# A change to a kernel

A Trainium2 kernel in Tile for eight cores. Each change is traced through the code before it is run; then its result is given, and at the end why.

## The inputs

From the reference program:

~~~python
D_MODEL = 1024
BATCH = 1
SEQ = 256
DEPTH = 2
CHUNK = 64
QBLK = 128
EPS = 1e-6
A_HEADS = 8
A_HEAD_DIM = 64
A_WIDTH = A_HEADS * A_HEAD_DIM
A_DECAY_LORA = 64
A_AAA_LORA = 64
A_GATE_LORA = 128
A_GN_EPS = 64e-5
A_DECAY_SCALE = 0.6065306597126334
A_SHIFT_COLS = 3 * A_WIDTH + A_DECAY_LORA + A_AAA_LORA + A_GATE_LORA
A_SPLIT_POINTS = (A_WIDTH, 2 * A_WIDTH, 3 * A_WIDTH, 3 * A_WIDTH + A_DECAY_LORA,
                  3 * A_WIDTH + A_DECAY_LORA + A_AAA_LORA)
B_HEADS = 8
B_HEAD_DIM = 64
B_WIDTH = B_HEADS * B_HEAD_DIM
C_HEADS = 4
C_QK_DIM = 64
C_V_DIM = 2 * C_QK_DIM
C_QK_COLS = C_HEADS * 2 * C_QK_DIM
C_WIDTH = C_HEADS * C_V_DIM
ROPE_THETA = 500000.0
C_ROT_DIMS = C_QK_DIM // 4
N_BRANCHES = 3
D_FF = 2816
CONV_WIDTH = 3
GROUP_POINTS = (A_SHIFT_COLS,
                A_SHIFT_COLS + 3 * B_WIDTH,
                A_SHIFT_COLS + 3 * B_WIDTH + 2 * C_QK_COLS + C_WIDTH)
IN_COLS = GROUP_POINTS[2] + N_BRANCHES * D_MODEL
def setup_float32(seed: int = 0) -> dict:
    key = jax.random.key(0)
    ks = iter(jax.random.split(key, 40))
    nrm = lambda shape, scale: scale * jax.random.normal(next(ks), shape, jnp.float32)
    L, D = DEPTH, D_MODEL
    return {
        'x': nrm((BATCH, SEQ, D), 1.0),
        'norm_mix_g': 1.0 + nrm((L, D), 0.02),
        'norm_ffn_g': 1.0 + nrm((L, D), 0.02),
        'w_in': nrm((L, D, IN_COLS), D ** -0.5),
        'rwkv_mu': jax.random.uniform(next(ks), (L, A_SHIFT_COLS), jnp.float32),
        'rwkv_w0': nrm((L, A_WIDTH), 0.5),
        'rwkv_w_up': nrm((L, A_DECAY_LORA, A_WIDTH), 0.5 * A_DECAY_LORA ** -0.5),
        'rwkv_a0': nrm((L, A_WIDTH), 0.5),
        'rwkv_a_up': nrm((L, A_AAA_LORA, A_WIDTH), 0.5 * A_AAA_LORA ** -0.5),
        'rwkv_g_up': nrm((L, A_GATE_LORA, A_WIDTH), A_GATE_LORA ** -0.5),
        'rwkv_k_k': 0.85 + nrm((L, A_WIDTH), 0.05),
        'rwkv_k_a': 1.0 + nrm((L, A_WIDTH), 0.05),
        'rwkv_r_k': nrm((L, A_HEADS, A_HEAD_DIM), 0.1),
        'rwkv_ln_w': 1.0 + nrm((L, A_WIDTH), 0.02),
        'rwkv_ln_b': nrm((L, A_WIDTH), 0.02),
        'diff_lambda': nrm((L, 4, C_QK_DIM), 0.1),
        'diff_subln_g': 1.0 + nrm((L, C_V_DIM), 0.02),
        'w_branch_a': nrm((L, A_WIDTH, D), A_WIDTH ** -0.5),
        'w_branch_b': nrm((L, B_WIDTH, D), B_WIDTH ** -0.5),
        'w_branch_c': nrm((L, C_WIDTH, D), C_WIDTH ** -0.5),
        'w_out': nrm((L, D, D), D ** -0.5),
        'ffn_w_up': nrm((L, D, 2 * D_FF), D ** -0.5),
        'ffn_conv_w': nrm((L, CONV_WIDTH, 2 * D_FF), CONV_WIDTH ** -0.5),
        'ffn_conv_b': nrm((L, 2 * D_FF), 0.02),
        'ffn_w_down': nrm((L, D_FF, D), D_FF ** -0.5),
        'norm_final_g': 1.0 + nrm((D,), 0.02),
    }
def setup_float32(seed=0):
    import zlib
    import numpy as np
    out = dict(_drawn_inputs(seed))
    spreads = {}
    factors = {'norm_ffn_g': 2.879,
     'rwkv_k_k': 8.0,
     'rwkv_ln_w': 7.148,
     'rwkv_ln_b': 6.401,
     'diff_lambda': 5.249,
     'diff_subln_g': 4.801,
     'ffn_conv_b': 2.954,
     'norm_final_g': 2.794}
    for name, (base, spread) in spreads.items():
        noise = np.random.default_rng([zlib.crc32(name.encode()), seed]).standard_normal(out[name].shape)
        drawn = base * np.exp(spread * noise) if base else spread * noise
        out[name] = __import__('jax').numpy.asarray(drawn.astype(out[name].dtype))
    for name, factor in factors.items():
        out[name] = (out[name] * factor).astype(out[name].dtype)
    return out
def setup_inputs():
    return {k: jnp.asarray(v).astype(jnp.bfloat16) for k, v in setup_float32(0).items()}
~~~

## The kernel

This version passes the check below. Parts that the changes do not touch are left out, as marked.

~~~python
from contextlib import ExitStack
import numpy as np
import ml_dtypes
import concourse.bass as bass
from concourse import mybir
F32 = mybir.dt.float32
BF = mybir.dt.bfloat16
ACTF = mybir.ActivationFunctionType
ALU = mybir.AluOpType
AX = mybir.AxisListType
ALL = ("core_a", "core_b", "hbm")
L = 2
KAP = 0.6065306597126334 / 2.0
NEG = -1.0e30
# ... lines 15 to 23 left out
def _consts():
    i = np.arange(128)
    eye = (i[:, None] == i[None, :]).astype(np.float32)
    ge = (i[:, None] >= i[None, :]).astype(np.float32)
    lt = (i[:, None] < i[None, :]).astype(np.float32)
    le = (i[:, None] <= i[None, :]).astype(np.float32)
    mid = (i <= 63).astype(np.float32)[:, None]
    cum = np.concatenate([le - mid, lt - mid], axis=1)
    rope = np.zeros((128, 128), np.float32)
    for m in range(2):
        for d in range(8):
            rope[m * 64 + d + 8, m * 64 + d] = -1.0
            rope[m * 64 + d, m * 64 + d + 8] = 1.0
# ... lines 37 to 40 left out
    for m in range(2):
        for b in range(2):
            cs[m * 64 + b * 8:m * 64 + b * 8 + 8] = np.cos(ang)
            sn[m * 64 + b * 8:m * 64 + b * 8 + 8] = np.sin(ang)
    rs_ = np.arange(128)
    rl = np.arange(256)
    negb = NEG * np.concatenate([((127 - rs_)[None, :] >= i[:, None]), ((255 - rl)[None, :] >= 128 + i[:, None])], axis=1).astype(np.float32)
    parts = [("eye", eye), ("ones", np.ones((128, 128), np.float32)), ("cum", cum), ("mar", np.concatenate([lt, le], axis=1)),
             ("rope", rope), ("cos", cs), ("sin", sn), ("negb", negb)]
# ... lines 50 to 54 left out
    tab = np.concatenate([a for _, a in parts], axis=1).astype(ml_dtypes.bfloat16)
    per = []
    for r in range(8):
# ... lines 58 to 61 left out
        per.append(np.concatenate([msk, cs[:, h * 128:h * 128 + 128], sn[:, h * 128:h * 128 + 128]], axis=1))
    per = np.stack(per).astype(ml_dtypes.bfloat16)
    return off, tab, per
# ... lines 65 to 68 left out
        pp = es.enter_context(tc.psum_pool(name="pp", bufs=1))
        _body(tc, nc, ins, outs[0], sb, pp, es)
def _body(tc, nc, ins, out, sb, pp, es):
    V, S, G, T, SP = nc.vector, nc.scalar, nc.gpsimd, nc.tensor, nc.sync
# ... lines 73 to 78 left out
    thalf = T.partition_id() % 2
    vhalf = V.partition_id() % 2
# ... lines 81 to 84 left out
    def sbt(shape, dt, name):
        cnt[0] += 1
        nb = int(np.prod(shape[1:])) * (4 if dt == F32 else 2)
        if name in ("xt", "xg0", "xsc", "of"):
            return sb.tile(shape, dt, name=f"{name}_{cnt[0]}", tag="big", bufs=3)
        if inlayer[0]:
            return sb.tile(shape, dt, name=f"{name}_{cnt[0]}", tag=name, bufs=NB.get(name, 1))
        return sb.tile(shape, dt, name=f"{name}_{cnt[0]}")
    alt = {"pj": 0, "pa": 0, "px": 0, "pb": 0}
    def ps(tag, shape=None, dt=F32):
        cnt[0] += 1
        shape = shape or [128, 256]
        full = [128, 512] if dt == F32 else [128, 1024]
        if tag in alt:
            alt[tag] ^= 1
            tag = f"{tag}{alt[tag]}"
        t = pp.tile(full, dt, name=f"{tag}_{cnt[0]}", tag=tag, bufs=1)
        n = int(np.prod(shape[1:]))
        v = t[0:shape[0], 0:n]
        if len(shape) == 3:
            v = v.rearrange("p (a b) -> p a b", a=shape[1])
        return v
    def mm(o, l, r, start, stop, **kw):
        return T.matmul(o, lhsT=l, rhs=r, start=start, stop=stop, **kw)
    NT = tab_np.shape[1]
    eye = sbt([128, 128], BF, "eye")
# ... lines 111 to 113 left out
    per = sbt([128, 512], BF, "per")
    def C(n):
        o, w = off[n]
        return tab[:, o:o + w]
    groups = {
# ... lines 119 to 126 left out
        "ck": (704, 128, 3840, "c"),
# ... lines 128 to 135 left out
    for l in range(L):
# ... lines 137 to 144 left out
        ws.append(w)
# ... lines 146 to 153 left out
    def load_win(l, names):
        src = ins["w_in"][l]
        for n in names:
# ... lines 157 to 159 left out
            elif mul == "c":
                sl = src[:, bass.ds(chead * 128 + base, wd)]
            else:
                sl = src[:, bass.ds(pid * mul + base, wd)]
# ... lines 164 to 171 left out
    def load_up(l, gs=(0, 1)):
        for g in gs:
            dma(out=ws[l].up[:, :, 352 * g:352 * g + 352],
                in_=ins["ffn_w_up"][l][:, bass.ds(pid * 352 + 2816 * g, 352)].rearrange("(k p) c -> p k c", p=128))
# ... lines 176 to 184 left out
    wup = sbt([128, L, 64], BF, "wup")
    aup = sbt([128, L, 64], BF, "aup")
    gup = sbt([128, L, 64], BF, "gup")
    lnw = sbt([128, L, 64], BF, "lnw")
    lnb = sbt([128, L, 64], BF, "lnb")
    dlam = sbt([128, L, 4, 64], BF, "dlam")
# ... lines 191 to 193 left out
    SP.dma_start(out=eye[:], in_=tab_d[:, 0:128])
    for tb in range(2):
        SP.dma_start(out=xt[:, tb, :], in_=ins["x"][0, tb * 128:(tb + 1) * 128, :])
    S.dma_start(out=prow[0:8, :], in_=ins["norm_mix_g"][0].rearrange("(k p) -> k p", p=128))
    for l in range(L):
        S.dma_start(out=prow[8 + 2 * l:10 + 2 * l, :], in_=ins["rwkv_mu"][l, 1536:1792].rearrange("(w c) -> w c", w=2))
    V.memset(wup[:], 0.0)
    G.dma_start(out=p64[:, 0:192].rearrange("l (g c) -> l g c", g=3),
                in_=ins["rwkv_mu"][:, 0:1536].rearrange("l (g c) -> l g c", g=3)[:, :, bass.ds(gpid * 64, 64)])
# ... lines 203 to 208 left out
    e1 = off["rope"][0]
    load_win(0, ("dd", "k", "r"))
    SP.dma_start(out=tab[:, 128:e1], in_=tab_d[:, 128:e1])
    load_win(0, ("ck", "cq"))
    SP.dma_start(out=tab[:, e1:], in_=tab_d[:, e1:])
    load_win(0, ("v", "qb", "kb", "vb", "cv"))
    SP.dma_start(out=per[:], in_=per_d[bass.ds(pid, 1), :, :].rearrange("o p c -> (o p) c"))
# ... lines 216 to 219 left out
    SP.dma_start(out=prow2[0:1, :], in_=ins["norm_mix_g"][1:2, bass.ds(pid * 128, 128)])
# ... lines 221 to 224 left out
    SP.dma_start(out=crow[0:6, :].rearrange("r (g c) -> r g c", g=2),
                 in_=ins["ffn_conv_w"][:, :, :].rearrange("l j (g c) -> (l j) g c", g=2)[:, :, bass.ds(pid * 352, 352)])
    SP.dma_start(out=crow[6:8, :].rearrange("r (g c) -> r g c", g=2),
                 in_=ins["ffn_conv_b"][:, :].rearrange("l (g c) -> l g c", g=2)[:, :, bass.ds(pid * 352, 352)])
    SP.dma_start(out=xsl[:], in_=ins["x"][0, :, bass.ds(pid * 128, 128)].rearrange("(b p) d -> p b d", p=128))
# ... lines 230 to 236 left out
    for n, shp in (("PB", [128, 256]), ("PK", [128, 256]), ("kq", [128, 256]), ("tdw", [128, 256]), ("th", [128, 2, 128]),
                   ("aum", [128, L, 2, 128]), ("PAR", [128, 2, 2, 128]),
                   ("ZT", [128, 128]), ("kBp", [128, 256]), ("rkk", [128, 256]), ("qr2", [128, 2, 128])):
# ... lines 240 to 255 left out
    fst = sbt([128, 1], F32, "fst")
    V.memset(fst[:], 0.0)
    vtz = sbt([128, 2, 128], BF, "vtz")
    V.memset(vtz[:], 0.0)
    md = [sbt([128, 4, 2, 128], BF, f"md{l}") for l in range(L)]
    for l in range(L):
# ... lines 262 to 264 left out
    for n, shp, dt in (("BC", [128, 8, 256], BF), ("A", [128, 8, 128], BF), ("M", [128, 8, 256], BF), ("X1", [128, 8, 256], BF),
# ... lines 266 to 268 left out
        dests.append(exs[n][:])
    exs["F0"], exs["F1"] = exs["BC"], exs["M"]
    cc = es.enter_context(tc.collective(replica_groups=[list(range(8))], shared_outs=dests, sems=14 * L))
# ... lines 272 to 280 left out
    def tr_small(dst, src, n):
        T.transpose(dst, src, eye[0:n, 0:n])
# ... lines 283 to 288 left out
        S.activation(out=dact[0:64, 0:1], in_=src[0:64], func=func)
# ... lines 290 to 298 left out
    for tb in range(2):
        S.activation(out=junk[:], in_=xt[:, tb, :], func=ACTF.Square, accum_out=ss0[:, tb:tb + 1])
    for k in range(8):
        p = ps(("px", "pb")[k % 2], [128, 256], BF)
        for tb in range(2):
            T.transpose(p[:, tb * 128:(tb + 1) * 128], xt[:, tb, k * 128:(k + 1) * 128], eye[:])
        V.tensor_scalar(out=xg0[:, k, :], in0=p, scalar1=pcol[:, k:k + 1], scalar2=None, op0=ALU.mult)
# ... lines 306 to 315 left out
    V.tensor_scalar(out=omu[:], in0=pcol[:, 14:18], scalar1=-1.0, scalar2=1.0, op0=ALU.mult, op1=ALU.add)
    okr = sbt([128, 4], F32, "okr")
    V.tensor_scalar(out=okr[:, 0:2], in0=p64c[:, 0:2], scalar1=-1.0, scalar2=1.0, op0=ALU.mult, op1=ALU.add)
    V.tensor_scalar(out=okr[0:64, 2:4], in0=p64c[0:64, 2:4], scalar1=-1.0, scalar2=1.0, op0=ALU.mult, op1=ALU.add)
# ... lines 320 to 328 left out
    def build_md(l, E, idx):
        for i in idx:
            n = 64 if i == 2 else 128
            for j in range(2):
                sc = mucol(l, i, j)
                if E is S:
                    S.activation(out=md[l][0:n, i, j, 0:n], in_=eye[0:n, 0:n], func=ACTF.Copy, scale=sc[0:n])
                else:
                    E.tensor_scalar(out=md[l][0:n, i, j, 0:n], in0=eye[0:n, 0:n], scalar1=sc[0:n], scalar2=None, op0=ALU.mult)
# ... lines 338 to 341 left out
    der = sbt([64, 5, L], F32, "der")
    V.tensor_scalar(out=der[:, 0, :], in0=p64c[0:64, 6:8], scalar1=-1.0, scalar2=None, op0=ALU.mult)
    V.tensor_scalar(out=der[:, 1, :], in0=p64c[0:64, 6:8], scalar1=0.5, scalar2=None, op0=ALU.mult)
    V.tensor_scalar(out=der[:, 2, :], in0=p64c[0:64, 4:6], scalar1=0.5, scalar2=None, op0=ALU.mult)
    V.tensor_scalar(out=der[:, 3, :], in0=p64c[0:64, 8:10], scalar1=0.5, scalar2=None, op0=ALU.mult)
    V.tensor_scalar(out=der[:, 4, :], in0=p64c[0:64, 8:10], scalar1=-0.5, scalar2=1.0, op0=ALU.mult, op1=ALU.add)
    rkc = sbt([128, L], BF, "rkc")
# ... lines 349 to 351 left out
    def make_rs(ss):
        ve = sbt([128, 2], F32, "ve0")
        V.tensor_scalar(out=ve[:], in0=ss, scalar1=1.0 / 1024.0, scalar2=1e-6, op0=ALU.mult, op1=ALU.add)
        vr = sbt([128, 2], F32, "vr0")
        G.tensor_tensor(out=vr[:], in0=ve[:], in1=mhalf[:], op=ALU.pow)
        return vr
# ... lines 358 to 360 left out
    def bc_rs(vr, name, bank="pb"):
        dgr = sbt([128, 2, 128], F32, "dgr")
        for tb in range(2):
            V.tensor_scalar(out=dgr[:, tb, :], in0=eye[:], scalar1=vr[:, tb:tb + 1], scalar2=None, op0=ALU.mult)
        p = ps(bank)
        T.matmul(p, lhsT=onesf[:], rhs=dgr[:].rearrange("p a b -> p (a b)"), start=True, stop=True)
        rs = sbt([128, 256], F32, name)
        S.copy(rs[:], p)
        return rs
    ssn = ss0
    guh = sbt([128, L, 64], BF, "guh")
    nlam, subgs = [], []
    subg = sbt([128, L], F32, "subg")
    nl = sbt([128, L], F32, "nl")
    pr = sbt([128, 2 * L, 64], F32, "pr")
    lsm = sbt([128, 2 * L], F32, "lsm")
    lex = sbt([128, L, 2], F32, "lex")
    def lam_pool():
        G.tensor_scalar(out=guh[:], in0=gup[:], scalar1=0.5, scalar2=None, op0=ALU.mult)
        d4 = dlam[:].rearrange("p l a c -> p (l a) c")
        G.tensor_tensor(out=pr[:], in0=d4[:, 0:4 * L:2, :], in1=d4[:, 1:4 * L:2, :], op=ALU.mult)
    def lam_pe():
        ppr2 = ps("pj0", [128, 6], BF)
        tr_small(ppr2, prow2[:, :], 6)
        V.tensor_copy(pcol[:, 8:14], ppr2)
    def lam_sum():
        V.tensor_reduce(out=lsm[:], in_=pr[:], axis=AX.X, op=ALU.add)
        S.activation(out=lex[:].rearrange("p l a -> p (l a)"), in_=lsm[:], func=ACTF.Exp)
    def lam_fin():
        V.tensor_tensor(out=nl[:], in0=lex[:, :, 1], in1=lex[:, :, 0], op=ALU.subtract)
        for l in range(L):
            linit = 0.8 - 0.6 * float(np.exp(-0.3 * l))
            V.tensor_scalar(out=nl[:, l:l + 1], in0=nl[:, l:l + 1], scalar1=-linit, scalar2=None, op0=ALU.add)
            V.tensor_scalar(out=subg[:, l:l + 1], in0=pcol[:, 12 + l:13 + l], scalar1=1.0 - linit, scalar2=None, op0=ALU.mult)
            nlam.append(nl[:, l:l + 1])
            subgs.append(subg[:, l:l + 1])
    def late_setup():
        xs = sbt([128, 256], F32, "xs")
        p = ps("pb", [128, 256], BF)
        for tb in range(2):
            T.transpose(p[:, tb * 128:(tb + 1) * 128], xsl[:, tb, :], eye[:])
        S.copy(xs[:], p)
        gfh = sbt([128, L], F32, "gfh")
# ... lines 404 to 409 left out
        for g in range(2):
            S.copy(cw[:, 3 * g:3 * g + 2, :], pc[:, 3 * g:3 * g + 2, :])
            S.copy(cw[0:96, 3 * g + 2, :], pc[0:96, 3 * g + 2, :])
        return xs, gfh, cw
    def dg_list(l):
        def one(j, t):
            fw = FT[t % 3][1]
            return lambda: V.tensor_scalar(out=dg[0:fw, j, t, 0:fw], in0=eye[0:fw, 0:fw], scalar1=cw[0:fw, t, l * 3 + j:l * 3 + j + 1], scalar2=None,
# ... lines 418 to 421 left out
    xall = xg0
    xs = None
    for l in range(L):
        w = ws[l]
        PAR, PB, PK, kq, tdw, ZT, th = [padded[n] for n in ("PAR", "PB", "PK", "kq", "tdw", "ZT", "th")]
        v2 = lambda t: t.rearrange("p (c t) -> p c t", c=2)
        lt, le, ml = C("mar")[:, 0:128], C("mar")[:, 128:256], None
        bc2 = lambda t: t.unsqueeze(1).to_broadcast([128, 2, 128])
# ... lines 430 to 438 left out
                return True
            return f
        def proj(c, pt, rhs, n=None):
            n = n or (lambda k: rhs[:, k, :])
            return [pmm(pt, w.win[:, k, c:c + 128], n(k), k == 0, k == 7) for k in range(8)]
        def run(fs):
            for f in fs:
                f()
        def mixmm(o, idx, b):
            mm(o, md[l][:, idx, 0, :], b[:, 0:256], True, False)
            mm(o, md[l][:, idx, 1, :], b[:, 1:257], False, True)
        def vbproj(c, pt):
            return [pmm(pt, xall[:, k, c * 128:(c + 1) * 128], w.win[:, k, 832:1024], k == 0, k == 7) for k in range(8)]
        if True:
            b0, b1, b2, b3 = mixbuf
            kBp, qr_, rkk = padded["kBp"], padded["qr2"], padded["rkk"]
            qB = b2
            pp0 = ps("pj0")
            pp1 = ps("pj1")
            def projh(c, pt, h):
                return [pmm(pt[:, HS[h]], w.win[:, k, c:c + 128], xall[:, k, HS[h]], k == 0, k == 7) for k in range(8)]
            fdd = projh(128, pp0, 0) + projh(0, pp1, 0) + projh(128, pp0, 1) + projh(0, pp1, 1)
            run(fdd[0:1])
            if l > 0:
                hold[0] = lastmm[0]
                load_win(l, ("cq", "v", "qb", "kb", "vb", "cv", "ga", "gb", "gc"))
                load_br(l)
                load_up(l)
            run(fdd[1:32])
            vr = make_rs(ssn[:])
            dgr = sbt([128, 2, 128], F32, "dgr")
            prs = ps("pb1")
            for tb in range(2):
                V.tensor_scalar(out=dgr[:, tb, :], in0=eye[:], scalar1=vr[:, tb:tb + 1], scalar2=None, op0=ALU.mult)
                mm(prs[:, HS[tb]], onesf[:], dgr[:, tb, :], True, True)
            rs = sbt([128, 256], F32, "rs")
            if l == 0:
# ... lines 476 to 485 stand in the diff
            for j in range(2):
                mm(paa, aum[:, l, j, :], b0[:, j:j + 256], j == 0, j == 1)
            S.activation(out=tdw[0:64, :], in_=pdw[0:64, :], func=ACTF.Tanh)
            tha = sbt([64, 256], BF, "tha")
# ... lines 490 to 496 stand in the diff
            S.activation(out=th[:, :, 0:64], in_=pz, func=ACTF.Tanh, scale=0.5)
# ... lines 498 to 508 stand in the diff
            km = sbt([64, 256], BF, "km")
            V.tensor_scalar(out=km[:], in0=tha[:], scalar1=der[:, 3, l:l + 1], scalar2=der[:, 4, l:l + 1], op0=ALU.mult, op1=ALU.add)
            ab = sbt([64, 256], BF, "ab")
            V.tensor_tensor(out=ab[:], in0=pk[0:64, :], in1=a1[:], op=ALU.mult)
            E1 = sbt([64, 256], BF, "E1")
            E1i = sbt([64, 256], BF, "E1i")
            E2 = sbt([64, 256], BF, "E2")
            S.activation(out=v2(E1i[:]), in_=pcum[:, :, 0:128], func=ACTF.Exp, scale=KAP)
            S.activation(out=v2(E2[:]), in_=pcum[:, :, 128:256], func=ACTF.Exp, scale=-KAP)
            S.activation(out=v2(E1[:]), in_=pcum[:, :, 0:128], func=ACTF.Exp, scale=-KAP)
            fd0 = sbt([64, 1], F32, "fd0")
            S.copy(fd0[:], pcum[:, 0, 127:128])
            pn = ps("pa1", [128, 2])
            for c in range(2):
                mm(pn[:, c:c + 1], kq[:, c * 128:(c + 1) * 128], C("ones")[:, 0:1], True, True)
            V.tensor_tensor(out=PB[0:64, :], in0=ab[:], in1=E1i[:], op=ALU.mult)
            V.scalar_tensor_tensor(out=PAR[0:64, :, 0, :], in0=v2(pk[0:64, :]), scalar=der[:, 0, l:l + 1], in1=v2(E2[:]), op0=ALU.mult, op1=ALU.mult)
            pvk = ps("pj1", [128, 2, 256])
# ... lines 527 to 553 stand in the diff
            G.tensor_tensor(out=raq[:], in0=cqs[:], in1=per[:, 256:384], op=ALU.mult)
            for k in range(6, 8):
                G.tensor_tensor(out=xsc[:, k, :], in0=xall[:, k, :], in1=rs[:], op=ALU.mult)
            plc0 = ps("pa1", [128, 128], BF)
            plc1 = ps("pj0", [128, 128], BF)
# ... lines 559 to 567 stand in the diff
            mm(prq, C("rope"), cqs[:], True, True)
            fd = sbt([64, 1], F32, "fd")
# ... lines 570 to 577 stand in the diff
                mm(pq[:, 1, :], P[c], Pt[c], True, True)
                if i < 5:
                    mm(pq[:, 0, :], Pt[c], P[c], True, True)
                sq[c] = pq
            def evac(i, c):
                nq = sbt([128, 2, 128], BF, "nq")
                ev = V.tensor_copy if c == 0 else S.copy
                if i < 5:
                    ev(nq[:], sq[c])
                else:
                    ev(nq[:, 1, :], sq[c][:, 1, :])
                P[c], Pt[c] = nq[:, 0, :], nq[:, 1, :]
            Ts = [None]
            def tcopy():
                t_ = sbt([128, 2, 128], BF, "Ts")
                S.copy(t_[:], Tp)
                Ts[0] = t_
            def tmul():
                for c in range(2):
                    mm(Tp[:, c, :], P[c], Ts[0][:, c, :], False, True, skip_group_check=True)
            square(0, 0)
            square(0, 1)
# ... lines 600 to 617 stand in the diff
                G.tensor_tensor(out=qr_[m * 64:(m + 1) * 64, m, :], in0=raq[m * 64:(m + 1) * 64, :], in1=rbq[m * 64:(m + 1) * 64, :], op=ALU.add)
# ... lines 619 to 632 stand in the diff
            V.tensor_tensor(out=PK[0:64, :], in0=kp[:], in1=E1i[:], op=ALU.mult)
            V.tensor_tensor(out=kBp[64:128, ::-1], in0=pqk[64:128, :], in1=rs[64:128, :], op=ALU.mult)
            pv = ps("px0", [128, 2, 64])
            for c in range(2):
                for j in range(2):
                    mm(pv[:, c, :], b2[:, c * 128 + j:c * 128 + j + 128], md[l][:, 2, j, 0:64], j == 0, j == 1)
            square(3, 0)
            square(3, 1)
            tmul()
            vt = vtz[:, :, 0:64]
            S.copy(vt, pv)
            p2 = ps("px1", [128, 2, 128])
            for c in range(2):
                mm(p2[:, c, :], PK[:, c * 128:(c + 1) * 128], PAR[:, c, 0, :], True, True)
            pcs = ps("pb0", [128, 2, 256])
# ... lines 648 to 653 stand in the diff
            LMK = sbt([128, 2, 128], BF, "LMK")
            V.tensor_tensor(out=LMK[:], in0=p2, in1=bc2(lt), op=ALU.mult)
            square(4, 0)
            square(4, 1)
            tmul()
# ... lines 659 to 672 stand in the diff
            mm(pR[:, 128:192], PAR[:, 1, 0, :], eye[:, 0:64], True, True)
            Rs = sbt([128, 192], BF, "Rs")
            square(5, 0)
# ... lines 676 to 682 stand in the diff
            for c in range(2):
                mm(p2r[:, 2 + c, :], PB[:, c * 128:(c + 1) * 128], PAR[:, c, 1, :], True, True)
            if l == 0:
                lam_sum()
# ... lines 687 to 762 stand in the diff
            V.tensor_scalar(out=om[:, 1:386], in0=omt[:, 1:386], scalar1=-0.5, scalar2=0.5, op0=ALU.mult, op1=ALU.add)
# ... lines 764 to 790 stand in the diff
            G.tensor_tensor(out=vsr[:], in0=s3[:], in1=mhalf[:, 0:1], op=ALU.pow)
            ABt = sbt([128, 3, 128], BF, "ABt")
            V.tensor_tensor(out=ABt[:, 0, ::-1], in0=Rb[:, 0:128], in1=Rb[:, 1:129], op=ALU.subtract)
            V.tensor_tensor(out=ABt[:, 1:3, :].rearrange("p a b -> p (a b)")[:, ::-1], in0=Rb[:, 129:385], in1=Rb[:, 130:386], op=ALU.subtract)
            for c in range(2):
                V.bn_aggr(out=mv[:, c, :], in_=st6[:, c, :])
            ve = sbt([128, 2], F32, "ve")
# ... lines 798 to 819 stand in the diff
            pay_i = V.tensor_scalar(out=payb[:, 0:128], in0=pyc, scalar1=subgs[l], scalar2=None, op0=ALU.mult)
            w1 = sbt([128, 2, 64], F32, "w1")
            b1_ = sbt([128, 2, 64], F32, "b1")
            for c in range(2):
                V.scalar_tensor_tensor(out=b1_[:, c, :], in0=vt[:, c, :], scalar=gb_[:, c, 64:65], in1=lnb[:, l, :], op0=ALU.mult, op1=ALU.add)
            b2_ = sbt([128, 2, 64], F32, "b2")
            G.tensor_tensor(out=b2_[:], in0=b1_[:], in1=gb_[:, :, 0:64], op=ALU.mult)
            V.tensor_tensor(out=w1[:], in0=gb_[:, :, 0:64], in1=lnw[:, l, :].unsqueeze(1).to_broadcast([128, 2, 64]), op=ALU.mult)
            y = sbt([128, 2, 64], BF, "y")
# ... lines 829 to 838 stand in the diff
            S.copy(payb[:, 128:256], pob)
            for c in range(2):
                V.scalar_tensor_tensor(out=y[:, c, :], in0=t1[:, c, :], scalar=vrg[:, c:c + 1], in1=b2_[:, c, :], op0=ALU.mult, op1=ALU.add)
            exBC = bcast("BC", payb[:], l)
            py = ps("pa0", [128, 128], BF)
            T.transpose(py, y[:].rearrange("p c v -> p (c v)"), eye[:])
            payA = sbt([128, 128], BF, "payA")
            V.tensor_copy(payA[:], py)
            exA = bcast("A", payA[:], l)
            run(fgt[4:16])
            gts = []
            for gi in range(3):
                if gi == 2:
                    pgt = ps("pj0")
                    run(proj(1280, pgt, xsc))
                else:
                    pgt = pgg[:, gi, :]
                gt_ = sbt([128, 256], BF, "gt")
                S.activation(out=gt_[:], in_=pgt, func=ACTF.Tanh, scale=0.5)
                gts.append(gt_)
            if l == 0:
                xs, gfh, cw = late_setup()
            xsg = sbt([128, 256], F32, "xsg")
            G.tensor_scalar(out=xsg[:], in0=xs[:], scalar1=pcol[:, 9 + l:10 + l], scalar2=None, op0=ALU.mult)
            pmC = ps("px0")
            for h in range(4):
                i_ = mm(pmC.rearrange("p (a t) -> p a t", a=2), w.wc[:, h, :], exBC[:, 2 * h:2 * h + 2, 0:128], h == 0, h == 3)
                if h == 0:
                    hold[0] = i_
                    load_dn(l, (0,))
            mC = sbt([128, 256], F32, "mC")
            V.scalar_tensor_tensor(out=mC[:], in0=gts[2][:], scalar=1.0, in1=pmC, op0=ALU.add, op1=ALU.mult)
            mB = sbt([128, 256], F32, "mB")
            for i in range(2):
                pmB = ps(("pb0", "pb1")[i], [128, 128])
                for h in range(8):
                    mm(pmB, w.wb[64 * i:64 * i + 64, h, :], exBC[64 * i:64 * i + 64, h, 128:256], h == 0, h == 7)
# ... lines 876 to 889 left out
            preload(ACTF.Silu, paym[:, 0:1])
# ... lines 891 to 893 left out
            run(dgs[0:10])
# ... lines 895 to 905 left out
            def stats(xsv, n, filler=()):
                sqs = sbt([128, 256], BF, "sqs")
                pst = ps("pb0", [128, 2])
                for tb in range(2):
                    S.activation(out=sqs[:, HS[tb]], in_=xsv[:, HS[tb]], func=ACTF.Square)
                    mm(pst[:, tb:tb + 1], sqs[:, HS[tb]], C("ones")[:, 0:1], True, True)
                run(filler[0:3])
                stp = sbt([128, 2], F32, "stp")
                V.tensor_copy(stp[:], pst)
                run(filler[3:])
                st_ = bcast(n, stp[:], l)
                ss = sbt([128, 2], F32, "ss")
                V.tensor_reduce(out=ss[:], in_=st_[:].rearrange("p r t -> p t r"), axis=AX.X, op=ALU.add)
# ... lines 919 to 921 left out
            gn = pcol[:, 8:9] if l + 1 < L else pcol[:, 11:12]
            xs1g = sbt([128, 256], F32, "xsg")
            pus = {}
            def up(t, gi, bank, h=None, kr=(0, 8)):
# ... lines 926 to 930 left out
                for k in range(*kr):
# ... lines 932 to 935 left out
                    if l + 1 < L and t == 0 and gi == 0 and k == 0 and h == 0:
# ... lines 937 to 948 left out
            def silu(t):
                fw = FT[t][1]
                sl_ = sbt([128, 256], BF, "sl")
                S.activation(out=sl_[0:fw, :], in_=pcv[t, 0][0:fw, :], func=ACTF.Silu, bias=cw[0:fw, t, 6 + l:7 + l])
# ... lines 953 to 969 left out
            up(0, 0, "pj0", 0)
            up(0, 1, "pj1", 0)
            up(0, 0, "pj0", 1)
            up(0, 1, "pj1", 1)
            vr1 = make_rs(ss1[:])
            G.tensor_scalar(out=xs1g[:], in0=xs1[:], scalar1=gn, scalar2=None, op0=ALU.mult)
            rs1 = bc_rs(vr1, "rs", "px1")
            up(1, 0, "pb0")
# ... lines 978 to 981 left out
            up(1, 1, "pb1")
# ... lines 983 to 989 left out
            exF[0] = glu(0)
            uev(1, 1)
            conv(1, 1, "pa0")
            uev(2, 0)
            up(2, 1, "px1", 0)
            pus21 = [pus[2, 1]]
            conv(2, 0, "pa1")
            silu(2)
            exF[1] = glu(1)
            pus21.append(ps("pb0"))
            for k in range(8):
                mm(pus21[1][0:96, HS[1]], w.up[:, k, 608:704], x1[:, k, HS[1]], k == 0, k == 7)
            for h in range(2):
                V.tensor_tensor(out=ubuf[5][0:96, 2 + 128 * h:130 + 128 * h], in0=pus21[h][0:96, HS[h]], in1=rs1[0:96, HS[h]], op=ALU.mult)
            fw = FT[2][1]
            act2 = sbt([128, 256], BF, "act2")
            for h in range(2):
                pc2 = ps(("pa0", "pb1")[h], [128, 128])
                for j in range(3):
                    mm(pc2[0:fw, :], dg[0:fw, j, 5, 0:fw], ubuf[5][0:fw, j + 128 * h:j + 128 * h + 128], j == 0, j == 2)
                i_ = V.scalar_tensor_tensor(out=act2[0:fw, HS[h]], in0=pc2[0:fw, :], scalar=cw[0:fw, 5, 6 + l:7 + l], in1=acts[2][0:fw, HS[h]],
                                            op0=ALU.add, op1=ALU.mult)
                exF2 = bcast("F2", act2[0:fw, HS[h]], l, h)
            if l + 1 < L:
                hold[0] = i_
                load_win(l + 1, ("ck",))
                preload(ACTF.Exp, act2[0:96, 0:1])
            pds = [ps("pj0", [128, 128]), ps("pj1", [128, 128])]
            def down(t, h):
                src = exF2 if t == 2 else exF[t]
                for r in range(8):
                    mm(pds[h], w.dn[0:FT[t][1], t, r, :], src[:, r, HS[h]], t == 0 and r == 0, t == 2 and r == 7)
            payx2 = sbt([128, 256], BF, "payx")
            xs = sbt([128, 256], F32, "xs")
            down(0, 0)
            down(0, 1)
            for h in range(2):
                down(1, h)
# ... lines 1028 to 1039 stand in the diff
                xall = x2
    of = sbt([128, 2, 1024], BF, "of")
    xf = sbt([128, 2, 1024], BF, "of")
    vr = make_rs(ssn[:])
    for tb in range(2):
        for q in range(2):
            p = ps(("pa0", "pa1", "px0", "px1")[2 * tb + q], [128, 4, 128], BF)
            for k in range(4):
                T.transpose(p[:, k, :], x2[:, 4 * q + k, HS[tb]], eye[:])
            (V.tensor_copy if q else S.copy)(xf[:, tb, 512 * q:512 * q + 512], p.rearrange("p a b -> p (a b)"))
    for tb in range(2):
        for q in range(2):
            sl = slice(512 * q, 512 * q + 512)
            V.tensor_scalar(out=of[:, tb, sl], in0=xf[:, tb, sl], scalar1=vr[:, tb:tb + 1], scalar2=None, op0=ALU.mult)
            (S if q else SP).dma_start(out=out[0, tb * 128:(tb + 1) * 128, sl], in_=of[:, tb, sl])
~~~

## The check

Each version is built for the chip and then run in the instruction-level simulator with its race detector on. The run must end, and the outputs must be finite and agree with the reference within bounds. A version can fail by a data race, a semaphore race, a deadlock, NaN or inf, wrong values, a read of memory that it has not written, or a refusal by the build. The simulator fills memory that was never written with NaN and refuses most reads of bytes that still belong to an earlier tile. Tile gives a tile its slot at its first write; tiles of one tag take their slots in the order in which the code first writes them, while other ready work may be reordered; a deadlock over slots is found when the kernel is built. The race detector takes semaphore waits and drains, with what follows from them, as order. Queue order serves between TensorE's matmuls and transposes, except in the row-tile case below; on another engine it does not order a compute instruction's write after an earlier compute instruction's read, whatever the distance. It also counts as data races, when nothing orders them, two engines on one PSUM bank and 32-partition quadrant, reads included; two matmuls from different row tiles of one tiling mode into one bank and quadrant; and two Pool instructions in which different Q7 cores both read or both write the same 16 partitions, the cores being counted from each operand's start partition. A wait on an engine's compute instruction covers its earlier compute instructions. Most reads of SBUF or PSUM bytes last written under another tensor's name are refused, padding included.

## Change 1, to the kernel above

~~~diff
--- before.py
+++ after.py
@@ -476,10 +476,12 @@
                 build_md(0, G, (2, 3))
             pck = ps("pb0")
             fck = proj(704, pck, xall)
-            run(fck[0:4])
+            run(fck)
             S.copy(rs[:], prs)
             V.tensor_tensor(out=b0[:, 1:257], in0=pp0, in1=rs[:], op=ALU.mult)
             V.tensor_tensor(out=b1[:, 1:257], in0=pp1, in1=rs[:], op=ALU.mult)
+            ck = sbt([128, 256], BF, "ck")
+            V.tensor_tensor(out=ck[:], in0=pck, in1=rs[:], op=ALU.mult)
             pdw = ps("pa0")
             mixmm(pdw, 0, b0)
             paa = ps("pa1")
@@ -490,7 +492,6 @@
             S.activation(out=tha[:], in_=paa[0:64, :], func=ACTF.Tanh, scale=0.5, bias=der[:, 2, l:l + 1])
             pk = ps("px1")
             mixmm(pk, 1, b1)
-            run(fck[4:5])
             pz = ps("pa0", [128, 2, 64])
             for c in range(2):
                 mm(pz[:, c, :], tdw[:, c * 128:(c + 1) * 128], wup[:, l, :], True, True)
@@ -498,11 +499,15 @@
             pcum_ = ps("px0", [128, 2, 256])
             mm(pcum_, C("ones"), C("cum").unsqueeze(1).to_broadcast([128, 2, 256]), True, True)
             pcum = pcum_[0:64]
-            run(fck[5:8])
+            pcq = ps("pj0", [128, 128])
+            fcq = proj(576, pcq, None, lambda k: xall[:, k, bass.ds(thalf * 128, 128)])
+            run(fcq[0:4])
             for c in range(2):
                 mm(pcum_[:, c, :], th[:, c, :], C("cum"), False, True, skip_group_check=True)
-            pcq = ps("pj0", [128, 128])
-            run(proj(576, pcq, None, lambda k: xall[:, k, bass.ds(thalf * 128, 128)]))
+            prkq = ps("pb0", [128, 384])
+            prk, prq = prkq[:, 0:256], prkq[:, 256:384]
+            mm(prk, C("rope"), ck[:], True, True)
+            run(fcq[4:8])
             S.activation(out=kq[0:64, :], in_=pk[0:64, :], func=ACTF.Square, scale=k_k(l))
             a1 = sbt([64, 256], BF, "a1")
             V.tensor_scalar(out=a1[:], in0=tha[:], scalar1=der[:, 1, l:l + 1], scalar2=der[:, 1, l:l + 1], op0=ALU.mult, op1=ALU.add)
@@ -527,27 +532,27 @@
             pvq, pqk = pvk[:, 0, :], pvk[:, 1, :]
             fvq = proj(384, pvq, xall)
             fkb = proj(448, pqk, xall)
-            run(fvq[0:4])
+            run(fvq)
             p1 = ps("pa0", [128, 2, 128])
             for c in range(2):
                 mm(p1[:, c, :], PB[:, c * 128:(c + 1) * 128], PAR[:, c, 0, :], True, True)
-            ck = sbt([128, 256], BF, "ck")
-            V.tensor_tensor(out=ck[:], in0=pck, in1=rs[:], op=ALU.mult)
             n2m = sbt([128, 2], F32, "n2m")
             V.tensor_scalar(out=n2m[:], in0=pn, scalar1=1e-24, scalar2=None, op0=ALU.max)
             n2r = sbt([128, 2], F32, "n2r")
             V.reciprocal(n2r[:], n2m[:])
+            cqs = sbt([128, 128], BF, "cqs")
+            V.tensor_tensor(out=cqs[:], in0=pcq, in1=rs[:, bass.ds(vhalf * 128, 128)], op=ALU.mult)
+            rbk = sbt([128, 256], BF, "rbk")
+            V.tensor_tensor(out=rbk[:], in0=prk, in1=C("sin"), op=ALU.mult)
             xsc = sbt([128, 8, 256], BF, "xsc")
             rak = sbt([128, 256], BF, "rak")
             raq = sbt([128, 128], BF, "raq")
             rsb = sbt([64, 256], BF, "rsb")
             S.copy(rsb[:], pk[64:128, :])
-            run(fvq[4:7])
+            run(fkb[0:7])
             LMB = sbt([128, 2, 128], BF, "LMB")
             for c in range(2):
                 V.scalar_tensor_tensor(out=LMB[:, c, :], in0=p1[:, c, :], scalar=n2r[:, c:c + 1], in1=lt, op0=ALU.mult, op1=ALU.mult)
-            cqs = sbt([128, 128], BF, "cqs")
-            V.tensor_tensor(out=cqs[:], in0=pcq, in1=rs[:, bass.ds(vhalf * 128, 128)], op=ALU.mult)
             for k in range(6):
                 G.tensor_tensor(out=xsc[:, k, :], in0=xall[:, k, :], in1=rs[:], op=ALU.mult)
             G.tensor_tensor(out=rak[:], in0=ck[:], in1=C("cos"), op=ALU.mult)
@@ -559,9 +564,7 @@
             lc = sbt([128, 2, 128], BF, "lc")
             P, Pt = [lc[:, 0, :], lc[:, 1, :]], [LMB[:, 0, :], LMB[:, 1, :]]
             T.transpose(plc0, LMB[:, 0, :], eye[:])
-            prkq = ps("pb0", [128, 384])
-            prk, prq = prkq[:, 0:256], prkq[:, 256:384]
-            mm(prk, C("rope"), ck[:], True, True)
+            run(fkb[7:8])
             T.transpose(plc1, LMB[:, 1, :], eye[:])
             V.tensor_copy(lc[:, 0, :], plc0)
             S.copy(lc[:, 1, :], plc1)
@@ -570,8 +573,6 @@
             V.tensor_tensor(out=fd[:], in0=pcum[:, 1, 128:129], in1=fd0[:], op=ALU.subtract)
             kp = sbt([64, 256], BF, "kp")
             V.tensor_tensor(out=kp[:], in0=pk[0:64, :], in1=km[:], op=ALU.mult)
-            run(fvq[7:8])
-            run(fkb[0:1])
             sq = [None, None]
             def square(i, c):
                 pq = ps(("pa0", "pa1")[c], [128, 2, 128])
@@ -600,18 +601,23 @@
             Tp = ps("pj0", [128, 2, 128])
             mm(Tp, eye[:], eye[:].unsqueeze(1).to_broadcast([128, 2, 128]), True, False)
             mm(Tp, eye[:], LMB[:], False, True)
-            run(fkb[1:3])
+            pvb = ps("pb1", [128, 2, 192])
+            fvb = vbproj(0, pvb[:, 0, :]) + vbproj(1, pvb[:, 1, :])
             evac(0, 0)
             evac(0, 1)
             tcopy()
-            rbk = sbt([128, 256], BF, "rbk")
-            V.tensor_tensor(out=rbk[:], in0=prk, in1=C("sin"), op=ALU.mult)
-            rbq = sbt([128, 128], BF, "rbq")
-            V.tensor_tensor(out=rbq[:], in0=prq, in1=per[:, 384:512], op=ALU.mult)
+            V.tensor_tensor(out=b2[:, 1:257], in0=pvq, in1=rs[:], op=ALU.mult)
             square(1, 0)
             square(1, 1)
             tmul()
-            run(fkb[3:5])
+            run(fvb[0:3])
+            evac(1, 0)
+            evac(1, 1)
+            tcopy()
+            S.activation(out=fst[0:64, :], in_=fd[:], func=ACTF.Exp, scale=KAP)
+            rbq = sbt([128, 128], BF, "rbq")
+            V.tensor_tensor(out=rbq[:], in0=prq, in1=per[:, 384:512], op=ALU.mult)
+            V.tensor_tensor(out=PAR[0:64, :, 1, :], in0=v2(rsb[:]), in1=v2(E1[:]), op=ALU.mult)
             kr_ = sbt([128, 256], BF, "ro")
             G.tensor_tensor(out=kr_[:], in0=rak[:], in1=rbk[:], op=ALU.add)
             for m in range(2):
@@ -619,14 +625,10 @@
             G.tensor_tensor(out=rkk[0:64, :], in0=rsb[:], in1=kp[:], op=ALU.mult)
             if l == 0:
                 lam_pool()
-            evac(1, 0)
-            evac(1, 1)
-            tcopy()
-            V.tensor_tensor(out=b2[:, 1:257], in0=pvq, in1=rs[:], op=ALU.mult)
             square(2, 0)
             square(2, 1)
             tmul()
-            run(fkb[5:8])
+            run(fvb[3:6])
             evac(2, 0)
             evac(2, 1)
             tcopy()
@@ -648,6 +650,7 @@
             def score(m):
                 mm(pcs[:, m, :], eye[:], per[:, 0:256], True, False)
                 mm(pcs[:, m, :], qr_[:, m, :], kr_[:], False, True)
+            score(0)
             evac(3, 0)
             evac(3, 1)
             tcopy()
@@ -659,14 +662,14 @@
             pbt = ps("pj1", [128, 2, 128], BF)
             T.transpose(pbt[:, 0, :], PB[:, 0:128], eye[:])
             T.transpose(pbt[:, 1, :], PK[:, 0:128], eye[:])
-            pvb = ps("pb1", [128, 2, 192])
-            fvb = vbproj(0, pvb[:, 0, :]) + vbproj(1, pvb[:, 1, :])
-            run(fvb[0:3])
+            score(1)
             bt = sbt([128, 2, 128], BF, "bt")
             evac(4, 0)
             evac(4, 1)
             tcopy()
-            V.tensor_tensor(out=PAR[0:64, :, 1, :], in0=v2(rsb[:]), in1=v2(E1[:]), op=ALU.mult)
+            nm = sbt([128, 2], F32, "nm")
+            nmx = sbt([128, 2], F32, "nmx")
+            V.tensor_reduce(out=nm[:, 0:1], in_=pcs[:, 0, :], axis=AX.X, op=ALU.max)
             pR = ps("px0", [128, 192])
             for c in range(2):
                 mm(pR[:, c * 64:c * 64 + 64], LMK[:, c, :], vt[:, c, :], True, True)
@@ -676,7 +679,7 @@
             square(5, 1)
             tmul()
             S.copy(Rs[:], pR)
-            score(0)
+            S.copy(bt[:], pbt)
             p2r = ps("px1", [128, 4, 128])
             for c in range(2):
                 mm(p2r[:, c, :], PK[:, c * 128:(c + 1) * 128], PAR[:, c, 1, :], True, True)
@@ -687,76 +690,71 @@
             evac(5, 0)
             evac(5, 1)
             tcopy()
-            S.copy(bt[:], pbt)
-            nm = sbt([128, 2], F32, "nm")
-            nmx = sbt([128, 2], F32, "nmx")
+            V.tensor_reduce(out=nm[:, 1:2], in_=pcs[:, 1, :], axis=AX.X, op=ALU.max)
+            V.tensor_scalar(out=nmx[:], in0=nm[:], scalar1=-0.125, scalar2=None, op0=ALU.mult)
             pR2 = ps("px0", [128, 192])
             mm(pR2, eye[:], Rs[:], True, True)
             mm(pR2[:, 0:64], Pt[0], Rs[:, 0:64], False, True, skip_group_check=True)
             mm(pR2[:, 64:192], Pt[1], Rs[:, 64:192], False, True, skip_group_check=True)
-            score(1)
-            V.tensor_reduce(out=nm[:], in_=pcs, axis=AX.X, op=ALU.max)
-            V.tensor_scalar(out=nmx[:], in0=nm[:], scalar1=-0.125, scalar2=None, op0=ALU.mult)
             Rp = sbt([128, 192], BF, "Rp")
             S.copy(Rp[:], pR2)
-            pz_ = ps("pj1", [128, 384])
-            mm(pz_, eye[:], C("negb"), True, True)
-            mm(pz_[:, 0:128], qB[:, 1:129], kBp[:, 128:256], False, True, skip_group_check=True)
+            run(fvb[6:9])
             Tf = Ts[0]
             pU0 = ps("pj0", [128, 64])
             mm(pU0, Tf[:, 0, :], Rp[:, 0:64], True, True)
             pzt = ps("pa1", [128, 128])
             mm(pzt, Rp[:, 64:192], Tf[:, 1, :], True, True)
-            mm(pz_[:, 128:384], qB[:, 129:257], kBp[:], False, True, skip_group_check=True)
+            pz_ = ps("pj1", [128, 384])
+            mm(pz_, eye[:], C("negb"), True, True)
             pS = ps("pa0", [128, 64])
             mm(pS, bt[:, 1, :], vt[:, 0, :], True, False)
-            U0 = sbt([128, 64], BF, "U0")
-            V.tensor_scalar(out=U0[:], in0=pU0, scalar1=n2r[:, 0:1], scalar2=None, op0=ALU.mult)
             LMBr = sbt([128, 2, 128], BF, "LMBr")
             LMKr = sbt([128, 2, 128], BF, "LMKr")
             V.tensor_tensor(out=LMBr[:], in0=p2r[:, 2:4, :], in1=bc2(le), op=ALU.mult)
-            S.activation(out=fst[0:64, :], in_=fd[:], func=ACTF.Exp, scale=KAP)
+            U0 = sbt([128, 64], BF, "U0")
+            V.tensor_scalar(out=U0[:], in0=pU0, scalar1=n2r[:, 0:1], scalar2=None, op0=ALU.mult)
+            V.tensor_tensor(out=LMKr[:], in0=p2r[:, 0:2, :], in1=bc2(le), op=ALU.mult)
+            sums = sbt([128, 2], F32, "sums")
+            es_ = []
+            def soft(m):
+                e_ = sbt([128, 256], BF, "e")
+                S.activation(out=e_[:], in_=pcs[:, m, :], func=ACTF.Exp, scale=0.125, bias=nmx[:, m:m + 1], accum_out=sums[:, m:m + 1])
+                es_.append(e_)
+            soft(0)
             S.copy(ZT[0:64, :], pzt[64:128, :])
+            soft(1)
+            mm(pz_[:, 0:128], qB[:, 1:129], kBp[:, 128:256], False, True, skip_group_check=True)
+            mm(pz_[:, 128:384], qB[:, 129:257], kBp[:], False, True, skip_group_check=True)
             mm(pS, bt[:, 0, :], U0[:], False, True)
             pU1 = ps("pj0", [128, 64])
             mm(pU1, Tf[:, 1, :], Rp[:, 64:128], True, False)
-            run(fvb[3:8])
+            run(fvb[9:13])
             S0 = sbt([128, 64], BF, "S0")
             V.tensor_scalar(out=S0[:], in0=pS, scalar1=fst[:], scalar2=None, op0=ALU.mult)
-            sums = sbt([128, 2], F32, "sums")
-            es_ = []
-            for m in range(2):
-                e_ = sbt([128, 256], BF, "e")
-                S.activation(out=e_[:], in_=pcs[:, m, :], func=ACTF.Exp, scale=0.125, bias=nmx[:, m:m + 1], accum_out=sums[:, m:m + 1])
-                es_.append(e_)
             S.activation(out=omt[:, 1:129], in_=pz_[:, 0:128], func=ACTF.Tanh, scale=0.0625)
             S.activation(out=omt[:, 130:386], in_=pz_[:, 128:384], func=ACTF.Tanh, scale=0.0625)
-            V.tensor_tensor(out=LMKr[:], in0=p2r[:, 0:2, :], in1=bc2(le), op=ALU.mult)
             mm(pU1, ZT[:], S0[:], False, True)
+            rc = sbt([128, 1], F32, "rc")
+            V.reciprocal(rc[:], sums[:, 1:2])
             U1 = sbt([128, 64], BF, "U1")
             V.tensor_scalar(out=U1[:], in0=pU1, scalar1=n2r[:, 1:2], scalar2=None, op0=ALU.mult)
+            if l == 0:
+                lam_pe()
+                lam_fin()
             po0 = ps("pa1", [128, 64])
             mm(po0, LMKr[:, 0, :], vt[:, 0, :], True, False)
             mm(po0, LMBr[:, 0, :], U0[:], False, True)
             po1 = ps("px0", [128, 64])
             mm(po1, LMKr[:, 1, :], vt[:, 1, :], True, False)
             mm(po1, PAR[:, 1, 1, :], S0[:], False, False)
-            run(fvb[8:14])
             mm(po1, LMBr[:, 1, :], U1[:], False, True)
-            if l == 0:
-                lam_pe()
             po = [po0, po1]
-            if l == 0:
-                lam_fin()
-            rc = sbt([128, 1], F32, "rc")
-            V.reciprocal(rc[:], sums[:, 1:2])
+            run(fvb[13:16])
             st6 = sbt([128, 2, 6], F32, "st6")
             mv = sbt([128, 2, 2], F32, "mv")
             qn = sbt([128, 1], F32, "qn")
+            V.scalar_tensor_tensor(out=qn[:], in0=sums[:, 0:1], scalar=nlam[l], in1=rc[:], op0=ALU.mult, op1=ALU.mult)
             V.bn_stats(out=st6[:, 0, :], in_=po[0])
-            V.scalar_tensor_tensor(out=qn[:], in0=sums[:, 0:1], scalar=nlam[l], in1=rc[:], op0=ALU.mult, op1=ALU.mult)
-            s2 = sbt([128, 1], F32, "s2")
-            V.scalar_tensor_tensor(out=s2[:], in0=sums[:, 0:1], scalar=1e-6, in1=sums[:, 0:1], op0=ALU.mult, op1=ALU.mult)
             At = sbt([128, 256], BF, "At")
             V.scalar_tensor_tensor(out=At[:], in0=es_[1][:], scalar=qn[:], in1=es_[0][:], op0=ALU.mult, op1=ALU.add)
             om = sbt([128, 386], F32, "om")
@@ -764,27 +762,27 @@
             V.bn_stats(out=st6[:, 1, :], in_=po[1])
             V.tensor_tensor_scan(out=Rb[:, 1:386], data0=om[:, 1:386], data1=sep[:, 1:386], initial=1.0, op0=ALU.mult, op1=ALU.add)
             vbc = sbt([128, 2, 192], BF, "vbc")
-            run(fvb[14:16])
+            for c in range(2):
+                S.activation(out=vbc[:, c, :], in_=pvb[:, c, :], func=ACTF.Copy, scale=vr[:, c:c + 1])
+            pdgl = ps("px1")
+            fdg = proj(256, pdgl, xsc)
+            run(fdg[0:3])
             pat = ps("pb0", [128, 2, 128], BF)
             for c in range(2):
                 T.transpose(pat[:, c, :], At[:, c * 128:(c + 1) * 128], eye[:])
-            for c in range(2):
-                S.activation(out=vbc[:, c, :], in_=pvb[:, c, :], func=ACTF.Copy, scale=vr[:, c:c + 1])
+            run(fdg[3:6])
             ATs = sbt([128, 2, 128], BF, "ATs")
             S.copy(ATs[:], pat)
-            pdgl = ps("px1")
-            fdg = proj(256, pdgl, xsc)
-            run(fdg[0:4])
             poc = ps("pb0", [128, 128])
             for c in range(2):
                 mm(poc, ATs[:, c, :], vbc[:, c, 64:192], c == 0, c == 1)
-            run(fdg[4:8])
+            run(fdg[6:8])
             osq = sbt([128, 128], BF, "osq")
             ms = sbt([128, 1], F32, "ms")
             S.activation(out=osq[:], in_=poc, func=ACTF.Square, scale=128.0 ** -0.5, accum_out=ms[:])
             S.copy(b3[:, 1:257], pdgl)
-            pdg = ps("pj0")
-            mixmm(pdg, 3, b3)
+            s2 = sbt([128, 1], F32, "s2")
+            V.scalar_tensor_tensor(out=s2[:], in0=sums[:, 0:1], scalar=1e-6, in1=sums[:, 0:1], op0=ALU.mult, op1=ALU.mult)
             s3 = sbt([128, 1], F32, "s3")
             V.tensor_tensor(out=s3[:], in0=s2[:], in1=ms[:], op=ALU.add)
             vsr = sbt([128, 1], F32, "vsr")
@@ -798,22 +796,28 @@
             V.tensor_scalar(out=ve[:], in0=mv[:, :, 1], scalar1=64e-5, scalar2=None, op0=ALU.add)
             vrg = sbt([128, 2], F32, "vrg")
             G.tensor_tensor(out=vrg[:], in0=ve[:], in1=mhalf[:, 0:2], op=ALU.pow)
-            sgt = sbt([128, 256], BF, "sgt")
-            S.activation(out=sgt[:], in_=pdg, func=ACTF.Tanh, scale=0.5)
-            oy = sbt([128, 128], BF, "oy")
-            S.activation(out=oy[:], in_=poc, func=ACTF.Copy, scale=vsr[:])
+            pdg = ps("pj0")
+            mixmm(pdg, 3, b3)
             pab = ps("pj1", [128, 3, 128], BF)
             for c in range(3):
                 T.transpose(pab[:, c, :], ABt[:, c, :], eye[:])
+            sgt = sbt([128, 256], BF, "sgt")
+            S.activation(out=sgt[:], in_=pdg, func=ACTF.Tanh, scale=0.5)
+            AB = sbt([128, 3, 128], BF, "AB")
+            S.copy(AB[:], pab)
+            oy = sbt([128, 128], BF, "oy")
+            S.activation(out=oy[:], in_=poc, func=ACTF.Copy, scale=vsr[:])
             pg = ps("pa0", [128, 2, 66])
             for c in range(2):
                 mm(pg[:, c, 0:64], sgt[:, c * 128:(c + 1) * 128], guh[:, l, :], True, False)
                 mm(pg[:, c, 0:64], C("ones"), guh[:, l, :], False, True)
                 mm(pg[:, c, 64:65], rkk[:, c * 128:(c + 1) * 128], rkc[:, l:l + 1], True, True)
+            pob = ps("pj1", [128, 128])
+            mm(pob[0:64, :], vbc[:, 0, 0:64], AB[:, 0, :], True, True)
+            mm(pob[64:128, :], vbc[:, 0, 0:64], AB[:, 1, :], True, False)
+            mm(pob[64:128, :], vbc[:, 1, 0:64], AB[:, 2, :], False, True)
             pyc = ps("pb1", [128, 128], BF)
             T.transpose(pyc, oy[:], eye[:])
-            AB = sbt([128, 3, 128], BF, "AB")
-            S.copy(AB[:], pab)
             gb_ = sbt([128, 2, 66], F32, "gb")
             S.copy(gb_[:, :, 0:65], pg[:, :, 0:65])
             payb = sbt([128, 256], BF, "payb")
@@ -829,10 +833,6 @@
             t1 = sbt([128, 2, 64], F32, "t1")
             for c in range(2):
                 V.scalar_tensor_tensor(out=t1[:, c, :], in0=po[c], scalar=mv[:, c, 0:1], in1=w1[:, c, :], op0=ALU.subtract, op1=ALU.mult)
-            pob = ps("pj1", [128, 128])
-            mm(pob[0:64, :], vbc[:, 0, 0:64], AB[:, 0, :], True, True)
-            mm(pob[64:128, :], vbc[:, 0, 0:64], AB[:, 1, :], True, False)
-            mm(pob[64:128, :], vbc[:, 1, 0:64], AB[:, 2, :], False, True)
             pgg = ps("px1", [128, 2, 256])
             fgt = proj(1024, pgg[:, 0, :], xsc) + proj(1152, pgg[:, 1, :], xsc)
             run(fgt[0:4])
@@ -1028,12 +1028,9 @@
                 down(2, h)
                 def nxs():
                     V.tensor_tensor(out=xs[:, HS[h]], in0=pds[h], in1=xs1[:, HS[h]], op=ALU.add)
-                if l + 1 == L:
-                    nxs()
+                nxs()
                 V.scalar_tensor_tensor(out=payx2[:, HS[h]], in0=pds[h], scalar=gn, in1=xs1g[:, HS[h]], op0=ALU.mult, op1=ALU.add)
                 x2 = bcast("X2", payx2[:, HS[h]], l, h)
-                if l + 1 < L:
-                    nxs()
             ssn = stats(xs[:], "S2")
             if l + 1 < L:
                 warm(3, payx2[:])
~~~

### Trace

1. The hunks in order.
   - H1: `run(fck)` whole; `ck` read from `pck` (pb0) early.
   - H2: `fck[4:5]` dropped.
   - H3: `pcq` (pj0) split 4+4 around the `pcum_` pair; `prkq` (pb0) and the `prk` matmul come early.
   - H4: `fvq` whole, `fkb[0:7]`; `cqs` and `rbk` earlier.
   - H5, H6: old `prk` lines become `fkb[7:8]`; other pieces dropped.
   - H7, H8: `pvb` (pb1) opened early; `b2`, `fst`, `rbq`, `PAR[..,1,:]` moved up.
   - H9, H10: `score(0)` and `score(1)` (pb0) earlier; first `nm` column reduced alone.
   - H11, H12: `bt` copy earlier; second reduction; `pz_`, `soft`, `LMKr`, `rc`, `lam_pe`, `lam_fin`, `fvb` pieces reordered.
   - H13: `vbc` before `pat`; `fdg` 3+3+2; `s2` later.
   - H14, H15: `pdg` later, `AB` earlier, `pob` (pj1) moved up.
   - H16: `nxs()` before `payx2` in both layers.

2. Do all projection pieces still run once and in order? `fck` runs 0..7. `fcq` runs 0:4, 4:8. `fvq` runs 0..7, then `fkb` 0:7 and 7:8. `fvb` runs 0:3, 3:6, 6:9, 9:13, 13:16, which is 16. `fdg` runs 0:3, 3:6, 6:8. Each group keeps its k=0 start and k=7 stop, so no sum is short.

3. Can one group's start clear another's open bits? The Trainium skill's PSUM page says a first matmul clears the bits of the whole bank in its quadrants, not the data. In pj1, `fvq` ends before `fkb[0]`. In pb1, `fvb[0:8]` fills columns 0..191, and index 8 starts the second half inside `run(fvb[6:9])`, after index 7. In pb0, `prk` is one finished matmul before `prq` starts. `score(0)` closes both of its matmuls before `score(1)` starts. `pcum_` is alone in px0 while `fcq[0:4]` goes to pj0. No open sum is cleared.

4. pb0 and its tenants: is any taken too early? The order is `pck`, `prkq`, `pcs`, `pat`, `poc`. `pck` has one reader, `ck[:]`, now written before `prkq`'s first matmul. `prkq` is read by `rbk` and `rbq`, both before `score(0)`. `pcs` is read by two reductions and by `soft(0)` and `soft(1)`, all before `pat`. `pat` is read by `S.copy(ATs[:], pat)` before `poc`. With one slot each, every first write follows the last reader in program order.

5. pj0: `pp0` → `pcq` → `plc1` → `Tp` → `pU0` → `pU1` → `ppr2` (layer 0) → `pdg` → `pgt`. `pp0` is read by `b0` before `fcq[0]`, and `cqs` reads `pcq` before `plc1`. `Tp`'s last `tcopy()` follows `evac(5, 1)`, before `pU0`. Does `lam_pe()` meet a live `pU1`? `V.tensor_scalar(out=U1[:], in0=pU1` stands above it. `V.tensor_copy(pcol[:, 8:14], ppr2)` frees the bank before `pdg`. That chain has no cycle.

6. pj1: `pp1` is read by `b1`; `pvk` by `b2` and `kBp`; then `pbt`, read by `S.copy(bt[:], pbt)`, now beside `Rs`. `pz_` follows it and is read by the two Tanh activations. `pab` follows, then `pob`. Could `pob` overwrite `pab`? `S.copy(AB[:], pab)` is emitted first, and `pob` also reads `AB`. `pob`'s reader `S.copy(payb[:, 128:256], pob)` comes later with no pj1 tenant between in the printed lines.

7. pb1: `prs` is read by `S.copy(rs[:], prs)` in H1. `pvb` is held from H7 until `vbc`; `pyc` is the next pb1 use. No printed `ps("pb1")` or alternating `ps("pb")` falls between. px1: `pk` is read by `rsb`, `kp` and the others, then `p2`, then `p2r`, whose readers `LMBr` and `LMKr` precede `pdgl`; `b3` reads that before `pgg`. In pa0 and pa1, `evac(5, c)` precedes `pS` and `pzt`, and `ZT` reads `pzt` before `po0`. px0 goes `pcum_`, `pv`, `pR`, `pR2`, `po1`, each read before the next.

8. Is any moved read ahead of its writer?
   - `ck` needs `rs`: the copy is two lines above.
   - `rbk` needs `prk`: H3 wrote it.
   - `rbq` needs `prq`: written at `mm(prq, C("rope"), cqs[:]`, earlier.
   - `fst` needs `fd`, and `PAR[..,1,:]` needs `rsb` and `E1`: all above.
   - `score(0)` needs `kr_` and both `qr_` halves: the Pool adds come in the preceding square(1)/square(2) section, after `rbq`.
   - `qn` needs `nlam[l]`: for layer 0 `lam_fin()` now runs before it, and `lam_sum()` earlier.
   - `rc` and `At` need `soft`: both calls are above.
   - `pab` needs `ABt`, written before `vrg`.
   - `b2`'s writer precedes `pv` and `pz_`.

   Each read has its own tile's writer ahead.

9. The reductions: `nm[:, 0:1]` and `nm[:, 1:2]` fill both columns before `nmx` reads them. Each input is `[128, 256]` reduced over X into `[128, 1]`, the same maximum as the joint form. `soft(0)` uses `nmx[:, 0:1]` and writes `sums[:, 0:1]`; `soft(1)` uses index 1. `es_[0]` and `es_[1]` keep their order.

10. Do two engines meet on one bank and quadrant? `rbk` on Vector reads pb0 near `prq`'s matmul; the reduction of `pcs[:, 0, :]` shares pb0 with score writes and Exp reads; `b2` reads pj1 where `fkb` wrote. Each pair is within one tile, and Tile serializes same-bank pairs of two engines within a tensor. Across tiles the slot release is the order, as in steps 4 to 7.

11. Row tiles and Pool: the moved matmuls contract over 128 partitions, so no second row tile arises. `pob[0:64]` and `pob[64:128]` differ only in column tile, and `pob[64:128]` is closed by its second matmul. The Pool sequence `rak`, `raq`, `kr_`, `qr_`, `rkk` keeps its order and operands; `qr_` at start partition 64 reads `raq[64:128]` with other cores than wrote it, a true dependence that Tile makes wait. No new Pool pair appears.

12. Operand legality: every moved Vector operation has at most one PSUM input. None of the moved Pool operations touches PSUM. No new tile size appears, so SBUF does not grow.

13. H16: in layer 0, `nxs()` now writes `xs[:, HS[h]]` from `pds[h]` before `payx2` reads the same bank. Both are Vector reads; `down(2, h)` ends the sum first. `ssn = stats(xs[:], "S2")` still follows both halves, so the value is unchanged. `h` is bound at the immediate call.

14. Left out: `pmm`'s body, `NB`, lines 15 to 23 and the warm-up helper; the order of first writes per SBUF tag is what the printed lines give, and each tag keeps its number of live tiles.

15. Weighing: no fault was found. The riskiest new access is `pcs` in pb0 entered at `score(0)` while `prkq` is still needed; it is closed by `rbq` and `rbk`, both emitted before `score(0)`. The long hold of pb1 by `pvb` is next, closed by `vbc` before `pyc`. The forecast is that the version passes.

Verdict before the run: it passes the check (chance of passing: 87 in 100).

### Result

The version passed the check.

## Why change 1 passed

A near version deadlocked:

~~~text
concourse.bass_interp.DeadlockException: Deadlock detected!
Tile pj0_196_720 (needed by I-721, InstMatmult from kernel.py::282) is waiting for a slot of tag 'pj0' of pool 'pp' (bufs=1); all of that tag's slots are held by pj0_194_709.
If the tiles on a line above must be live at the same time, raise bufs= for their tag or give some of them another tag.
Core 0, ins I-722, InstTensorCopy from kernel.py::385 deadlocked waiting for instruction I-721, InstMatmult from kernel.py::282 to complete in instruction I-722
Core 0, ins I-723, InstTensorTensor from kernel.py::390 deadlocked waiting for instruction I-722, InstTensorCopy from kernel.py::385 to start in instruction I-723
[cut]
~~~

From that version to this one:

~~~diff
--- before.py
+++ after.py
@@ -735,11 +735,11 @@
             S.activation(out=omt[:, 130:386], in_=pz_[:, 128:384], func=ACTF.Tanh, scale=0.0625)
             mm(pU1, ZT[:], S0[:], False, True)
-            if l == 0:
-                lam_pe()
-                lam_fin()
             rc = sbt([128, 1], F32, "rc")
             V.reciprocal(rc[:], sums[:, 1:2])
             U1 = sbt([128, 64], BF, "U1")
             V.tensor_scalar(out=U1[:], in0=pU1, scalar1=n2r[:, 1:2], scalar2=None, op0=ALU.mult)
+            if l == 0:
+                lam_pe()
+                lam_fin()
             po0 = ps("pa1", [128, 64])
             mm(po0, LMKr[:, 0, :], vt[:, 0, :], True, False)
~~~

The place that the near version broke is pj0 in layer 0. The tag has one slot, from `bufs=1`. `pU1` holds it until its reader, `V.tensor_scalar(out=U1[:], in0=pU1, ...)`, is done, and `lam_pe()` asks for the same slot with `ps("pj0", [128, 6], BF)`. In the passing version the `U1` line is emitted first, so the release comes before `ppr2`'s first write. The kernel before the change also had `U1` above `lam_pe()`.

The near version emitted `lam_pe()` and `lam_fin()` above `U1`. Its message says that pj0_196_720 waits for the slot held by pj0_194_709, that I-722, an InstTensorCopy, waits for I-721, and that I-723 waits for I-722 to start. So pj0_194 is `pU1` and pj0_196 is `ppr2`: only `S0` is named between them, and by the printed line counts 282 is the transpose in `tr_small`, 385 is the copy in `lam_pe()` and 390 is the first line of `lam_fin()`. I-722 is then `V.tensor_copy(pcol[:, 8:14], ppr2)`, and I-723 is the `nl` subtraction. The only reader that frees `pU1` stands behind them on Vector, which keeps its order, so nothing can move.

The rule comes from the message and the slot rule of the check: with one slot, and with Vector keeping its order, a last reader of the old tile that runs on Vector must be emitted ahead of Vector work that depends on the new tile. Nothing reaches a chip from the near version.

The trace in hindsight. The forecast was right. Step 5 decided it: it asked "Does `lam_pe()` meet a live `pU1`?" and closed that with the `U1` line standing above, which is the order that the near version broke.

Step 1 is false in one item: "`b2`, `fst`, `rbq`, `PAR[..,1,:]` moved up". `rbq` moved down, from before `square(1, 0)` to after `evac(1, 1)`; the other three moved up. Step 8 uses the right order, `rbq` before `kr_`. Step 8 miscounts elsewhere: `S.copy(rs[:], prs)` stands four lines above the read of `rs` for `ck`, not two, which does not change the order. Step 11 is false for one moved instruction: the transpose in `lam_pe()` contracts over 6 partitions, not 128; `ppr2` has pj0 to itself by then, so its conclusion stands.

Step 15 ranks `pcs` in pb0 as the riskiest access, while the near run shows pj0 at `lam_pe()`. Step 14's "each tag keeps its number of live tiles" rests on left-out `NB`. The pass settles slots at the build and values in the simulator only.

To carry over. When a helper that takes a single-slot PSUM tag is moved, check that the last reader of that tag's previous tile is emitted before the helper, above all when the helper's own dependents run on that reader's engine.
